# A change to a kernel

A Trainium2 kernel in raw Bass. Each change is traced through the code before it is run; then its result is given, and at the end why.

## The inputs

From the reference program:

~~~python
D_MODEL = 1024
BATCH = 1
SEQ = 512
DEPTH = 1
CHUNK = 64
N_ATTN_HEADS = 8
HEAD_DIM = 64
ATTN_WIDTH = N_ATTN_HEADS * HEAD_DIM
CONV_GROUPS = 8
CONV_WIDTH_CH = 512
CONV_K = 3
Q_BLOCK = 128
FFN_HIDDEN = int(math.ceil(8 * D_MODEL / 3 / 256) * 256)
RMS_EPS = 1e-6
_COLS = [ATTN_WIDTH, ATTN_WIDTH, ATTN_WIDTH, N_ATTN_HEADS,
         CONV_WIDTH_CH, CONV_WIDTH_CH, CONV_WIDTH_CH,
         D_MODEL, D_MODEL]
IN_COLS = sum(_COLS)
_SPLITS = list(np.cumsum(_COLS)[:-1])
N_MIXERS = 2
EXPAND = 2
BRANCH = EXPAND * D_MODEL
EPS = 1e-6
DA_HEAD = 64
DA_HEADS = BRANCH // (2 * DA_HEAD)
DA_VDIM = 2 * DA_HEAD
S5_GROUP = 16
S5_GROUPS = BRANCH // S5_GROUP
S5_STATE = 64
S5_CHUNK = 128
DT_MIN = 1e-3
DT_MAX = 1e-1
_drawn_inputs = setup_inputs
def setup_inputs(seed=0):
    out = dict(first_inputs(seed))
    for name, value in second_inputs(seed + 1).items():
        if name != "x":
            out[name + "_2"] = value
    return out
def setup_inputs(seed=0):
    import zlib
    import numpy as np
    out = dict(_drawn_inputs(seed))
    spreads = {}
    factors = {'l0_norm_g_2': 5.251,
     'l0_q_norm_g_2': 8.0,
     'l0_k_norm_g_2': 8.0,
     'l0_lam_q1_2': 8.0,
     'l0_lam_k1_2': 8.0,
     'l0_lam_q2_2': 38.344,
     'l0_lam_k2_2': 30.376,
     'l0_head_norm_g_2': 25.613}
    for name, (base, spread) in spreads.items():
        noise = np.random.default_rng([zlib.crc32(name.encode()), seed]).standard_normal(out[name].shape)
        drawn = base * np.exp(spread * noise) if base else spread * noise
        out[name] = __import__('jax').numpy.asarray(drawn.astype(out[name].dtype))
    for name, factor in factors.items():
        out[name] = (out[name] * factor).astype(out[name].dtype)
    return out
~~~

## The kernel

This version passes the check below. Parts that the changes do not touch are left out, as marked.

~~~python
from contextlib import ExitStack
import concourse.bass as bass
from concourse import mybir
F32 = mybir.dt.float32
F32R = mybir.dt.float32r
ACT = mybir.ActivationFunctionType
ALU = mybir.AluOpType
AX_X = mybir.AxisListType.X
P = 128
S = 512
D = 1024
TB = S // P
KD = D // P
FF = 2816
KF = FF // P
E2 = 2048
EPS = 1e-6
MASKED = -1e37
H1 = 8
H2 = 16
LAM0 = 0.2
QSEG = [0, 128, 384, 768]
KSEG = [0, 512, 896, 1152]
CAUSAL = 1280
C_Q, C_K, C_V, C_F, C_GB, C_GC, C_HC, C_SC, C_SA = 0, 512, 1024, 1536, 1544, 2056, 2568, 3080, 4104
PJ, SB, TBK = [0, 1, 2, 3], [4, 5], [6, 7]
HI4 = SB + TBK
PROJECTIONS = {"v", "qk", "cv", "gt", "br", "wo", "bo", "gu", "gp", "dn", "pj", "w2"}
BLOCKS = ["B11", "T3", "B21", "T2", "T1", "T4", "B22"]
BANKS = [0, 1, 0, 2, 3, 4, 3]
SUMS = ["T3", "T2", "T1", "T4"]
RING = [2, 3, 6, 7, 0, 1, 4, 5]
LASTJ = 10
class Once:
    def __init__(self, e):
        self.e, self.seen = e, {}
    def wait_ge(self, sem, value):
        if value > self.seen.get(sem.name, 0):
            self.seen[sem.name] = value
            self.e.wait_ge(sem, value)
class Half:
    def __init__(self, nk, nc, parts, special=None):
        self.nk, self.nc, self.parts, self.special = nk, nc, parts, special
        self.step = max(1, 512 // nc)
        self.pool = False
        self.pre = None
        self.cut = 0
        self.done = 0
        self.slot = None
        self.behind = None
        self.last = None
def row_bc(ap, n):
    return ap.rearrange("(a d) -> a d", a=1).to_broadcast([P, n])
def kview(w, k0, nk, c0, ncols):
    return w.rearrange("(k p) n -> p k n", p=P)[:, k0:k0 + nk, c0:c0 + ncols]
def flat(t):
    return t.rearrange("p a b -> p (a b)")
class Weights:
    def __init__(self, A, ot_v):
# ... lines 60 to 69 left out
        for j in range(4):
            for k in (0, 4):
                n = self.add(4, 384, [(P * i, 4, 0, kview(w_in, k, 4, c + P * j, P))
                                      for i, c in enumerate((C_GC, C_HC, C_GB))])
                self.h[n].pool = True
        self.gt = len(self.h)
        wb = A["w_branch"][0]
        for j in range(4):
            self.add(8, 256, [(0, 8, 0, kview(w_in, 0, 8, C_SC + 256 * j, 256))])
            self.add(8, 256, [(0, 8, 0, kview(w_in, 0, 8, C_SA + 256 * j, 256))])
            self.add(8, 256, [(0, 4, 4 * b, kview(wb[b], 0, 4, 256 * j, 256)) for b in range(2)])
        self.wo = len(self.h)
        for c in range(2):
            for k in (0, 4):
                self.add(4, 512, [(0, 4, 0, kview(A["w_out"][0], k, 4, 512 * c, 512))])
        self.mix = len(self.h)
        w_gu, w_dn = A["w_gate_up"][0], A["w_down"][0]
        for j in range(11):
            for k in (0, 4):
                self.add(4, 512, [(256 * i, 4, 0, kview(w_gu, k, 4, FF * i + 256 * j, 256)) for i in range(2)])
        self.dn = len(self.h)
        self.dn_k = [[16, 0, 4, 8, 12, 20], [20, 0, 4, 8, 12, 16]]
        for c in range(2):
            for k in self.dn_k[c]:
                nk = min(4, KF - k)
                self.add(nk, 512, [(0, nk, 0, kview(w_dn, k, nk, 512 * c, 512))])
        self.at = len(self.h)
        w_in2, w_out2 = A["l0_w_in_2"], A["l0_w_out_2"]
        for g in range(8):
            for a in (0, 2):
                for k in (0, 4):
                    self.add(4, 512, [(256 * i, 4, 0, kview(w_in2, k, 4, E2 * (a + i) + 256 * g, 256))
                                      for i in range(2)])
        for g in range(1, 8):
            self.h[self.at + 4 * g + 3].pool = True
        self.boundary(self.mix, "q", "ya2")
        self.h[self.mix].pre = []
        self.boundary(self.at, "gu0", "gu4")
        last = len(self.h) - 1
        self.ot, self.w2 = {}, {}
        for k, special in enumerate(("ot0", "ot1", "ot2")):
            self.ot[k] = self.add(4, 512, [(0, 4, 0, ot_v[4 * k:4 * k + 4].rearrange("h p s -> p h s"))], special)
            self.h[-1].pool = True
            self.w2[0, k] = self.add(4, 512, [(0, 4, 0, kview(w_out2, 4 * k, 4, 0, 512))])
        for c, k in ((1, 0), (1, 1), (1, 2), (0, 3), (1, 3)):
            self.w2[c, k] = self.add(4, 512, [(0, 4, 0, kview(w_out2, 4 * k, 4, 512 * c, 512))])
        self.h[last].pre = [self.ot[0], self.w2[0, 0]]
        self.h[self.w2[0, 0]].pre = [self.ot[1], self.w2[0, 1]]
        self.h[self.w2[0, 1]].pre = [self.ot[2], self.w2[0, 2]]
        for n, h in enumerate(self.h):
            if h.pre is None:
                h.pre = [n + 1]
        count = [0, 0, 0]
        for n, h in enumerate(self.h):
            count[n % 3] += 16 * len(h.parts)
            h.landed = count[n % 3]
    def add(self, nk, nc, parts, special=None):
        self.h.append(Half(nk, nc, parts, special))
        return len(self.h) - 1
    def boundary(self, n, special_b, special_c):
        h = self.h
        h[n - 1].special, h[n].special = special_b, special_c
        for i, pre in enumerate(([n - 3, n - 1], [n - 2, n], [n + 1], [], [n + 2], [])):
            h[n - 4 + i].pre = pre
        h[n + 1].pool = h[n + 2].pool = True
class Order:
    def __init__(self, W):
        self.W, self.steps, self.owners = W, [], []
        self.turns = 0
        self.spare = [SB[0], TBK[0], SB[1], TBK[1], PJ[3]]
        self.whole()
        self.at, self.mm, n = {}, {}, {}
        for s in self.steps:
            n[s[0]] = n.get(s[0], 0) + 1
# ... lines 144 to 150 left out
        self.hi, self.lo = {}, {}
# ... lines 152 to 158 left out
    def put(self, *step):
        self.steps.append(step)
    def split(self, n, upto):
        if n >= len(self.W.h):
            return
        h = self.W.h[n]
        while h.cut < min(upto, h.nk):
            if h.cut == 0 and h.special is None:
                h.slot = len(self.owners) % 2
                h.behind = self.owners[-2] if len(self.owners) >= 2 else None
                self.owners.append(n)
            self.put("split", n, h.cut // h.step)
            h.cut = min(h.cut + h.step, h.nk)
    def unit(self, n, total, nkt, *name):
        h = self.W.h[n]
        for i0 in range(0, nkt, 2):
            self.put(*name, i0)
            h.last = (*name, i0)
            h.done += min(2, nkt - i0)
            for p in h.pre:
                if p < len(self.W.h):
                    self.split(p, -(-4 * self.W.h[p].nk * h.done // (3 * total)))
            if i0 + 2 < nkt:
                yield
    def finish(self, gen):
        for _ in gen:
            pass
    def advance(self, gen, n):
        for _ in range(n):
            next(gen, None)
    def merge(self, a, na, b, nb):
        live, due = True, 0
        for _ in a:
            due += nb
            while live and due >= na:
                due -= na
                live = next(b, b) is not b
        self.finish(b)
    def bank(self):
        self.turns += 1
        return self.spare[self.turns % len(self.spare)]
    def whole(self):
        W, put, finish, advance, merge = self.W, self.put, self.finish, self.advance, self.merge
# ... lines 202 to 256 left out
        for c in range(2):
            for i, k0 in enumerate(W.dn_k[c][:6 - 2 * c]):
                if c == 0 and i < 5:
                    k1 = W.dn_k[0][i + 1]
                    for k in range(k1, min(k1 + 4, KF), 2):
                        put("gs", k)
                n = W.dn + 6 * c + i
                for tb in range(TB):
                    finish(self.unit(n, 4 * W.h[n].nk, W.h[n].nk, "dn", c, i, tb))
        self.waiting = []
        gen = self.proj2(0)
        self.block_end(1, W.dn + 10, gen, (2, 4))
        finish(gen)
        put("ab", 0)
        self.og_wait = []
        for g in range(7):
            merge(self.proj2(g + 1), 32, self.slots(2 * g, 2 * g + 2), 18)
        merge(self.w2_first(), 48, self.last_heads(), 36)
        for c in range(2):
            finish(self.w2_units(c, 3))
    def qk(self, which):
        for a in range(2):
            for j in range(4):
                yield from self.unit(2 + 2 * which + a, 16, 4, "qk", which, a, j)
                if a == 1:
                    self.put("qko", which, j)
                yield
    def conv_and_gates(self):
        n = self.W.cv
        for j in range(4):
            for a in range(2):
                for i in range(3):
                    yield from self.unit(n, 12, 4, "cv", j, a, i)
                    if a == 1:
                        self.put("cvo", j, i)
                    yield
                n += 1
        for i, m in ((0, 0), (0, 1), (1, 0)):
            yield from self.gate(0, i, m)
    def gate(self, j, i, m):
        yield from self.unit(self.W.gt + 3 * j + i, 16, 8, "gt", j, i, m)
        self.put("th", j, i, m)
        yield
    def attn1(self):
        put = self.put
        put("rb", 0, self.bank())
        yield
        put("rb", 1, self.bank())
# ... lines 305 to 327 left out
        put = self.put
# ... lines 329 to 346 left out
    def gate_up(self):
# ... lines 348 to 357 left out
        for j in range(1, LASTJ + 1):
            for p in range(7):
# ... lines 360 to 374 left out
                elif p == 4:
                    self.put("gs", 18)
                    self.split(self.W.dn, 2)
    def proj2(self, g):
        n = self.W.at + 4 * g
        if g == 0:
            order = [(i, tb) for tb in range(TB) for i in range(2)]
        else:
            order = [(i, tb) for i in range(2) for tb in range(TB)]
        for i, tb in order:
            yield from self.unit(n + i, 16, 4, "pj", g, 0, i, tb)
            if i == 1:
                if tb > 0:
                    self.put("qs", g, tb - 1)
                self.put("qn", g, tb)
                self.waiting.append((g, tb))
                if tb >= 2:
                    self.put("qt", *self.waiting.pop(0), self.bank())
            yield
        tail = 0
        for i in range(2):
            for tb in range(TB):
                yield from self.unit(n + 2 + i, 16, 4, "pj", g, 1, i, tb)
                if tail == 0:
                    self.put("qs", g, TB - 1)
                elif tail < 3:
                    self.put("qt", *self.waiting.pop(0), self.bank())
                tail += 1
                if i == 1:
                    self.put("vz", g, tb)
                yield
    def gate2(self, b=None):
        if self.og_wait:
            self.put("ga", self.og_wait.pop(), self.bank() if b is None else b, 0)
    def slot(self, h):
        put = self.put
        now, last, out = h < H2, 1 <= h <= H2, 2 <= h
        b = None
        if now:
            b = self.bank()
            put("s2", h, 0, b, self.bank())
            yield
        self.gate2(b)
        if last:
            put("t2", h - 1, 0, self.bank())
            yield
        if now:
            put("cb", h, 0)
            if h + 1 < H2:
                put("ab", h + 1)
        if last:
            put("t2", h - 1, 1, self.bank())
            yield
        if now:
            put("s2", h, 1, self.bank(), self.bank())
            put("cb", h, 1)
            yield
        if out:
            put("to", h - 2, self.bank())
            yield
        if last:
            put("t2", h - 1, 2, self.bank())
            yield
            put("t2", h - 1, 3, self.bank())
            yield
        if now:
            put("s2", h, 2, self.bank(), self.bank())
            put("cb", h, 2)
            yield
        if last:
            put("p2", h - 1, self.bank())
            self.og_wait.append(h - 1)
        if now:
            put("cb", h, 3)
        if last:
            yield
    def slots(self, a, b):
        for h in range(a, b):
            yield from self.slot(h)
    def last_heads(self):
        yield from self.slot(14)
        self.put("xb")
        yield from self.slot(15)
        yield from self.slot(16)
        yield
        yield
        self.gate2()
        for _ in range(3):
            yield
        self.put("to", 15, self.bank())
        yield
    def w2_units(self, c, k):
        for tb in range(TB):
            yield from self.unit(self.W.w2[c, k], 16, 4, "w2", c, k, tb)
            if k >= 2:
                self.put("yo", c, k, tb)
            yield
    def w2_first(self):
        for c in range(2):
            for k in range(3):
                yield from self.w2_units(c, k)
def build(nc, A, out, x1_d, x2_d, ot_d):
    ot_v = ot_d.rearrange("(h p) s -> h p s", p=P)
# ... lines 478 to 481 left out
    W = Weights(A, ot_v)
    H = W.h
    order = Order(W)
    STEPS, MM = order.steps, order.mm
    with ExitStack() as ctx:
        def sbuf(stack, name, shape, dt=F32):
            return stack.enter_context(nc.sbuf_tensor(name, shape, dt))
        def both(stack, name, shape):
            with ExitStack() as c:
                plain = sbuf(c, f"{name}_f", shape)
            return plain, sbuf(stack, name, shape, F32R)
        def sem(name):
            return ctx.enter_context(nc.semaphore(name))
        ps = [ctx.enter_context(nc.psum_tensor(f"ps{i}", [P, 512], F32)) for i in range(8)]
# ... lines 496 to 556 left out
        qn += [both(att, f"qn{i}", [P, S]) for i in (1, 2)]
        pth2 = sbuf(att, "pth2", [P, CAUSAL], F32R)
        ptl2 = sbuf(att, "ptl2", [P, CAUSAL], F32R)
        ots = [sbuf(att, f"ots{i}", [P, S]) for i in range(2)]
# ... lines 561 to 573 left out
        rq = sbuf(att, "rq", [P, 3, 8])
        hn = sbuf(att, "hn", [P, 8])
        att.close()
        special = {
            "ya": (flat(yah[:, :, :]), flat(yal[:, :, :])), "ya2": (flat(yah[:, :, :]), flat(yal[:, :, :])),
            "k": (flat(kh[:, :, :]), flat(kl[:, :, :])), "q": (flat(qh[:, :, :]), flat(ql[:, :, :])),
            "gu0": (flat(guh[:, 0:4, :]), flat(gul[:, 0:4, :])), "gu4": (flat(guh[:, 4:8, :]), flat(gul[:, 4:8, :])),
            "ot0": (flat(hth[:, 0:4, :]), flat(htl[:, 0:4, :])), "ot1": (flat(hth[:, 4:8, :]), flat(htl[:, 4:8, :])),
            "ot2": (flat(qkh[0][:, :, :]), flat(qkl[0][:, :, :])),
        }
        QK_USED = lambda g: 12 * g + 12
        QBS = [(0, 1), (2,), (3,)]
        behind_special = {
            "ya": None, "k": None, "q": ("mm", H[W.wo - 1].done), "ya2": ("mm", H[W.wo - 1].done),
            "gu0": ("mm", H[W.dn + 7].done), "gu4": ("mm", H[W.dn + 8].done),
            "ot0": ("mm", H[W.at + 30].done), "ot1": ("mm", H[W.at + 31].done), "ot2": ("s2", QK_USED(6)),
        }
        def wide(n):
            h = H[n]
            return special[h.special] if h.special else (whi[h.slot][:, :], wlo[h.slot][:, :])
        def chunk(n, c):
            h = H[n]
            return slice(c * h.step * h.nc, min((c + 1) * h.step, h.nk) * h.nc)
        HTH, HTL = (lambda k: hth[:, k, :]), (lambda k: htl[:, k, :])
        YAH, YAL = (lambda k: yah[:, k, :]), (lambda k: yal[:, k, :])
        YBH, YBL = (lambda k: qh[:, k, :]), (lambda k: ql[:, k, :])
        MGH = lambda k: (kh if k < 4 else vh)[:, k % 4, :]
        MGL = lambda k: (kl if k < 4 else vl)[:, k % 4, :]
        GUH, GUL = (lambda k: guh[:, k, :]), (lambda k: gul[:, k, :])
        def OTH(k):
            return (hth[:, k, :] if k < 8 else qkh[0][:, k - 8, :] if k < 12 else
                    (x12[0][0][:], x12[0][1][:], qkh[1][:, 0, :], qkh[1][:, 1, :])[k - 12])
        def OTL(k):
            return (htl[:, k, :] if k < 8 else qkl[0][:, k - 8, :] if k < 12 else
                    (x12[1][0][:], x12[1][1][:], qkl[1][:, 0, :], qkl[1][:, 1, :])[k - 12])
        mm, hi, lod, lop = sem("mm"), sem("hi"), sem("lo_dve"), sem("lo_pool")
        raw_in = [sem(f"raw_in{i}") for i in range(3)]
        x_in = [sem(f"x_in{i}") for i in range(4)]
# ... lines 612 to 638 left out
        ab_p, s2_pe, max2_d, exp2_a, rec2_d, p1_a, pn2_d, t2_pe, pt2_hi, pt2_lo, p2_pe, oc_a = (
            sem(n) for n in ("ab_p", "s2_pe", "max2_d", "exp2_a", "rec2_d", "p1_a", "pn2_d", "t2_pe", "pt2_hi", "pt2_lo",
                             "p2_pe", "oc_a"))
        ss_pe, hvar_d, hpow_p, og_p, to_pe, ot_d2, ot_hi, ot_lo, yo_d = (
            sem(n) for n in ("ss_pe", "hvar_d", "hpow_p", "og_p", "to_pe", "ot_d2", "ot_hi", "ot_lo", "yo_d"))
        SMALL = 16 * 14
# ... lines 645 to 647 left out
        HT = lambda blk, tb: 8 * blk + 2 * tb + 2
        HT_ALL = lambda blk: 8 * blk + 8
        MG_ALL = 8
        SPLITS = [16, 18, 0, 2, 4, 6, 8, 10, 12, 14, 20]
        GU = lambda k: SPLITS.index(k - k % 2) + 1
        BLOCK = lambda j, p: 7 * (j - 1) + p
        COMB = lambda j, i: 7 * (j - 1) + i
        U2, U3, C22, C21, GU1, C12, GU0 = range(1, 8)
        PRODUCT = lambda j, p: MM["gp", j, p, 3]
        BANK = lambda j, p: RING[(5 * (j - 1) + BANKS[p]) % 8]
# ... lines 658 to 665 left out
        S_LO = [None, 1, None, 2, 3, None, 4]
        def slot_of(j, p):
            s = (first_slot + BLOCK(j, p)) % 4
            cs = slice(1024 * (s % 2), 1024 * (s % 2) + 1024)
            return whi[s // 2][:, cs], wlo[s // 2][:, cs]
        def b_block(j, name):
            n = W.mix + 2 * j + int(name[1]) - 1
            c = 256 * (int(name[2]) - 1)
            return raw[n % 3][:, :].rearrange("p (k n) -> p k n", n=512)[:, :, c:c + 256]
        def t_place(j, name):
            return ts[(4 * (j - 1) + SUMS.index(name)) % 3][:, :, :]
        def block_of(j, p):
            return (b_block if BLOCKS[p][0] == "B" else t_place)(j, BLOCKS[p])
        four = lambda ap: ap.rearrange("p (k n) -> p k n", n=256)
        pair = lambda ap: ap.rearrange("p (k n) -> p k n", n=256)
        MIX_DONE = H[W.mix - 1].done
        DN_DONE = H[W.dn + 11].done
# ... lines 683 to 697 left out
        BO = lambda blk, tb: MM["bo", blk, 1, tb, 2]
        BSQ = lambda blk, tb, i: 12 * blk + (tb + 1 if i == 0 else 4 + 2 * tb + i)
        BVAR = lambda blk, tb, i: 12 * blk + 3 * tb + i
        BPOW = lambda blk, tb, i: 8 * blk + 2 * tb + i
        TG = lambda blk, tb, i: 8 * blk + 2 * tb + 1 + i
        XN = lambda blk, tb: 4 * blk + tb + 1
        RES = lambda blk, tb: 4 * blk + tb + 1
        block = ctx.enter_context(nc.Block())
        @block.tensor
        def _(e):
            pe = Once(e)
            free = {}
            def claim(b):
                for s, v in free.pop(b, ()):
                    pe.wait_ge(s, v)
            def three(n, o, c0, nat, xh, xl, kx, tok, first, last, kts, i0):
                h = H[n]
                wh, wl = wide(n)
                for kt in kts[i0:i0 + 2]:
                    pe.wait_ge(lop if h.pool else lod, order.lo[n, kt // h.step])
                    a, z = first and kt == kts[0], last and kt == kts[-1]
                    k, base = kx + kt - kts[0], kt * h.nc + c0
# ... lines 720 to 732 left out
            EVERY = slice(0, S)
            for s in STEPS:
# ... lines 735 to 811 left out
                elif kind == "rb":
# ... lines 813 to 817 left out
                    e.matmul(ps[b][:, :], l8, ctb[:, 0:S], start=True, stop=False)
                    e.matmul(ps[b][:, :], l8, ctb[:, S:2 * S], start=False, stop=True).then_inc(rb_pe, 1)
                    free[b] = [(bias_d, 4 * h + 4)]
                elif kind == "sc":
# ... lines 822 to 867 left out
                elif kind == "br":
# ... lines 869 to 876 left out
                    three(W.gt + 3 * j + 2, ps[b][:, :], P * m2, False, (YAH, YBH)[i], (YAL, YBL)[i], 0, EVERY, True,
                          True, range(4 * i, 4 * i + 4), i0).then_inc(mm, 1)
                    free[b] = [(mg_d, 3 * (2 * j + m2) + 1 + i)]
                elif kind == "wo":
# ... lines 881 to 888 left out
                elif kind == "bo":
                    blk, i, tb, i0 = a
                    E = ends[blk]
# ... lines 892 to 942 left out
                elif kind == "dn":
# ... lines 944 to 946 left out
                    if i0 == 0:
                        pe.wait_ge(gu_lo, GU(min(k0 + 2, KF - 1)))
                        if i == 0:
                            claim(b)
# ... lines 951 to 979 left out
                        c, qs = P if qb == 1 else 0, slice(P * qb, n)
                        for i in range(3):
                            for m in range(2):
                                r, o = slice(64 * m, 64 * m + 64), ps[(b0, b1)[m]][:, c:c + n]
                                left = (qkl if i == 2 else qkh)[i2][r, hh, qs]
                                right = (qkl if i == 1 else qkh)[i2][r, 2 + hh, 0:n]
                                mark = e.matmul(o, left, right, start=i == 0, stop=i == 2)
                                if i == 2 and qb == QBS[ev][-1]:
                                    mark.then_inc(s2_pe, 1)
                    for m in range(2):
                        free[(b0, b1)[m]] = [(max2_d, 8 * h + 2 * QBS[ev][-1] + m + 1)]
                elif kind == "t2":
                    h, kb, b = a
                    claim(b)
                    for qb in range(kb, TB):
                        pe.wait_ge(pn2_d, 4 * h + qb + 1)
                        m = e.transpose(ps[b][:, P * (qb - kb):P * (qb - kb) + P],
                                        px[2 * (h % 2)][:, QSEG[qb] + P * kb:QSEG[qb] + P * kb + P], ident[:])
                    m.then_inc(t2_pe, 1)
                    free[b] = [(pt2_lo, 4 * h + kb + 1)]
                elif kind == "p2":
                    h, b = a
                    g, vc = h // 2, slice(P * (h % 2), P * (h % 2) + P)
                    claim(b)
                    pe.wait_ge(vz_d, 8 * g + 8)
                    for kb in range(TB):
                        o, ks = ps[b][:, P * kb:S], slice(KSEG[kb], KSEG[kb] + S - P * kb)
                        vhi, vlo = v2h[g % 2][:, kb, vc], v2l[g % 2][:, kb, vc]
                        pe.wait_ge(pt2_lo, 4 * h + kb + 1)
                        e.matmul(o, vhi, pth2[:, ks], start=kb == 0, stop=False)
                        e.matmul(o, vlo, pth2[:, ks], start=False, stop=False)
                        m = e.matmul(o, vhi, ptl2[:, ks], start=False, stop=kb == TB - 1)
                    m.then_inc(p2_pe, 1)
                    free[b] = [(oc_a, 2 * h + 2)]
                elif kind == "ga":
                    h, b, c = a
                    claim(b)
                    pe.wait_ge(oc_a, 2 * h + 2)
                    pe.wait_ge(ones_made, 1)
                    for qb in range(TB):
                        m = e.matmul(ps[b][:, c + qb:c + qb + 1], osq[:, P * qb:P * qb + P], ones[:, 0:1], start=True, stop=True)
                    m.then_inc(ss_pe, 1)
                    free[b] = [(hvar_d, h + 1)]
                elif kind == "to":
                    h, b = a
                    claim(b)
                    pe.wait_ge(og_p, h + 1)
                    for qb in range(TB):
                        m = e.transpose(ps[b][:, P * qb:P * qb + P], og[:, qb, :], ident[:])
                    m.then_inc(to_pe, 1)
                    free[b] = [(ot_d2, h + 1)]
                elif kind == "w2":
                    c, k, tb, i0 = a
                    b = (PJ, HI4)[c][tb] if k == 3 else PJ[tb]
                    if i0 == 0:
                        if k < 3:
                            pe.wait_ge(lop, order.lo[W.ot[k], 3])
                        else:
                            pe.wait_ge(ot_lo, 4)
                        if k in (0, 3):
                            claim(b)
                    three(W.w2[c, k], ps[b][:, :], 0, True, OTH, OTL, 4 * k, slice(P * tb, P * tb + P), k in (0, 3),
                          k >= 2, R4, i0).then_inc(mm, 1)
                    if k == 2:
                        free[b] = [(yo_d, 4 * c + tb + 1)]
        @block.scalar
        def _(e):
            act = Once(e)
            def copy(out, in_, **how):
                return e.activation(out, in_, ACT.Copy, **how)
            e.dma_start(gpre[:], row_bc(A["norm_mix_pre"][0], D)).then_inc(gpre_in, 16)
# ... lines 1051 to 1054 left out
            for s in STEPS:
                kind, a = s[0], s[1:]
                if kind == "split":
# ... lines 1058 to 1060 left out
                    if c == 0:
# ... lines 1062 to 1064 left out
                        elif h.behind is not None:
                            act.wait_ge(mm, h.behind)
                    copy(wide(n)[0][:, cs], raw[n % 3][:, cs]).then_inc(hi, 1)
                elif kind == "normed":
                    tb, = a
# ... lines 1070 to 1080 left out
                elif kind == "vo":
                    tb, = a
                    act.wait_ge(mm, MM["v", 1, tb, 2])
                    copy(vh[:, tb, :], ps[PJ[tb]][:, :]).then_inc(v_hi, 1)
                elif kind == "wf":
                    act.wait_ge(small_in, SMALL)
                    copy(wfh[:], wfr[:]).then_inc(wf_hi, 1)
                    act.wait_ge(ident_made, 1)
                    copy(id8[:], ident[:, 0:H1]).then_inc(id8_made, 1)
                elif kind == "qko":
                    which, j = a
                    act.wait_ge(mm, MM["qk", which, 1, j, 2])
                    if which:
                        act.wait_ge(mm, H[3].done)
                    copy((qh, kh)[which][:, j, :], ps[PJ[j]][:, :], scale=(0.125, 1.0)[which]).then_inc(qk_hi, 1)
                elif kind == "fm":
                    act.wait_ge(fm_pe, 1)
                    copy(cv[0:H1, :], ps[TBK[1]][0:H1, :]).then_inc(ft_a, 1)
                elif kind == "ft":
                    act.wait_ge(f_d, 1)
# ... lines 1101 to 1108 left out
                elif kind == "cum":
                    act.wait_ge(ct_pe, 1)
                    act.wait_ge(ctb_made, 1)
                    copy(cth, ps[TBK[1]][0:H1, :], scale=-1.0).then_inc(ct_hi, 1)
                elif kind == "gains1":
                    act.wait_ge(ht_lo, HT_ALL(0))
                    e.dma_start(gpost[:], row_bc(A["norm_mix_post"][0], D)).then_inc(gpost_in, 16)
                    e.dma_start(gpre[:], row_bc(A["norm_ffn_pre"][0], D)).then_inc(gpre_in, 16)
                elif kind == "cvo":
                    j, t = a
                    if t == 0:
# ... lines 1120 to 1124 left out
                        else:
                            act.wait_ge(ya_lo, j)
                        copy(zt[:, 2:S + 2], ps[PJ[0]][:, :]).then_inc(gc_a, 1)
                    elif t == 2:
                        act.wait_ge(cv_d, 5 * j + 5)
                        copy(yah[:, j, :], cv[:]).then_inc(ya_hi, 1)
                elif kind == "sc":
                    j, ev, b0, b1 = a
# ... lines 1133 to 1138 left out
                elif kind == "dv":
                    j, ev = a
                    for h in (2 * j, 2 * j + 1):
                        for qb in QBS1[ev]:
                            sl, c = sx[h % 2][:, QSEG[qb]:QSEG[qb] + P * (qb + 1)], 4 * (h % 2) + qb
                            act.wait_ge(rec_d, AT1(h, qb))
                            copy(sl, sl, scale=rl[:, c:c + 1]).then_inc(pn_a, 1)
                elif kind == "tu":
                    h, kb, b = a
# ... lines 1148 to 1150 left out
                    act.wait_ge(pv_pe, h)
                    copy(pth[:, KSEG[kb]:KSEG[kb] + n], ps[b][:, 0:n]).then_inc(pt_hi, 1)
                elif kind == "pv":
                    h, b = a
                    j, r = h // 2, slice(64 * (h % 2), 64 * (h % 2) + 64)
                    act.wait_ge(pv_pe, h + 1)
                    act.wait_ge(sc_pe, SC1(h, 2))
                    copy(qh[r, j, :], ps[b][r, :]).then_inc(yb_hi, 1)
                elif kind == "th":
                    j, i, m2 = a
# ... lines 1161 to 1167 left out
                elif kind == "mg":
# ... lines 1169 to 1171 left out
                    act.wait_ge(yb_lo, H1)
                    copy(MGH(k), bt[0][:, 512 * m2:512 * m2 + 512], scale=0.5).then_inc(mg_hi, 1)
                elif kind == "bsq":
                    blk, = a
                    E = ends[blk]
# ... lines 1177 to 1212 left out
                elif kind == "hl":
                    to, i = a
                    act.wait_ge(s_d, (2, 4, 5, 6)[i])
                    copy(sh[to][:, :, :], sl_f[to][:, :, :]).then_inc(s_hi, 1)
                elif kind == "ws":
                    j, p = a
# ... lines 1219 to 1226 left out
                    else:
                        act.wait_ge(mm, H[W.mix - 2 if b < 2 else W.mix + 1].done)
                    copy(four(slot_of(j, p)[0]), block_of(j, p)).then_inc(blk_hi, 1)
                elif kind == "gx":
                    j, p = a
                    o = ps[BANK(j, p)][:, :]
                    if p == 0:
# ... lines 1234 to 1236 left out
                        else:
                            act.wait_ge(gm_d, 2)
                        copy(p1_t, o).then_inc(snap_a, 1)
                    elif p == 2:
                        act.wait_ge(mm, PRODUCT(j, 2))
# ... lines 1242 to 1247 left out
                elif kind == "gs":
# ... lines 1249 to 1253 left out
                    if k >= 2:
                        act.wait_ge(comb_d, COMB(k // 2, GU0))
                    copy(guh[:, k:k + 2, :], gu[:, k:k + 2, :]).then_inc(gu_hi, 1)
                elif kind == "gains2":
                    act.wait_ge(ht_lo, HT_ALL(1))
# ... lines 1259 to 1278 left out
                elif kind == "vz":
# ... lines 1280 to 1284 left out
                    else:
# ... lines 1286 to 1288 left out
                        act.wait_ge(mm, AT1_DONE)
                    copy(v2h[g % 2][:, tb, :], ps[PJ[tb]][:, 0:256]).then_inc(vz_a, 1)
                    e.activation(zs[g % 2][:, tb, :], ps[PJ[tb]][:, 256:512], ACT.Tanh, scale=0.5).then_inc(vz_a, 1)
                elif kind == "s2":
# ... lines 1293 to 1295 left out
                            sl = px[2 * (h % 2) + m][:, QSEG[qb]:QSEG[qb] + P * (qb + 1)]
                            c = 8 * (h % 2) + 2 * qb + m
                            act.wait_ge(max2_d, 8 * h + 2 * qb + m + 1)
                            e.activation(sl, sl, ACT.Exp, bias=nm2[:, c:c + 1], scale=-1.0,
                                         accum_out=ls2[:, c:c + 1]).then_inc(exp2_a, 1)
                elif kind == "cb":
                    h, qb = a
                    c = 8 * (h % 2) + 2 * qb
                    p1 = px[2 * (h % 2) + 1][:, QSEG[qb]:QSEG[qb] + P * (qb + 1)]
                    act.wait_ge(rec2_d, 2 * (4 * h + qb) + 2)
                    copy(p1, p1, scale=rl2[:, c + 1:c + 2]).then_inc(p1_a, 1)
                elif kind == "t2":
                    h, kb, b = a
                    n = S - P * kb
                    act.wait_ge(t2_pe, 4 * h + kb + 1)
                    act.wait_ge(p2_pe, h)
                    act.wait_ge(mm, AT1_DONE)
                    copy(pth2[:, KSEG[kb]:KSEG[kb] + n], ps[b][:, 0:n]).then_inc(pt2_hi, 1)
                elif kind == "p2":
                    h, b = a
                    act.wait_ge(p2_pe, h + 1)
                    act.wait_ge(to_pe, h)
                    act.wait_ge(ot_d2, h)
                    copy(oc[:], ps[b][:, :]).then_inc(oc_a, 1)
                    e.activation(osq[:], ps[b][:, :], ACT.Square).then_inc(oc_a, 1)
                elif kind == "to":
                    h, b = a
                    act.wait_ge(ot_d2, h + 1)
                    if h < 12:
                        e.dma_start(ot_v[h], ots[h % 2][:]).then_inc(ot_out[h % 2], 16)
                    else:
                        if h >= 14:
                            act.wait_ge(s2_pe, QK_USED(7))
                        else:
                            act.wait_ge(qt_pe, 32)
                        copy(OTH(h), ots[h % 2][:]).then_inc(ot_hi, 1)
                elif kind == "xb":
                    for tb in range(TB):
# ... lines 1334 to 1342 left out
        def _(e):
            dve = Once(e)
            def lower(out, src, hi_part):
                return e.tensor_tensor(out, src, hi_part.bitcast(F32), ALU.subtract)
            def lower_scaled(out, src, scale, hi_part):
                return e.scalar_tensor_tensor(out, src, scale, hi_part.bitcast(F32), ALU.mult, ALU.subtract)
            def times_gain(blk, tb, i):
                E = ends[blk]
# ... lines 1351 to 1363 left out
            def scaled(blk, tb):
                E = ends[blk]
                dve.wait_ge(bpow_p, BPOW(blk, tb, 2))
                dve.wait_ge(bsq_a, BSQ(blk, tb, 2))
                dve.wait_ge(gpre_in, 16 * (blk + 2))
                e.scalar_tensor_tensor(E["tms"][tb % 3], E["xs"][tb], st_at(8 * tb + 1), E["gpre"], ALU.mult,
                                       ALU.mult).then_inc(bxn_d, 1)
            for s in STEPS:
                kind, a = s[0], s[1:]
                if kind == "split" and not H[a[0]].pool:
                    n, c = a
                    cs = chunk(n, c)
                    whole_hi, whole_lo = wide(n)
                    dve.wait_ge(hi, order.hi[n, c])
                    lower(whole_lo[:, cs], raw[n % 3][:, cs], whole_hi[:, cs]).then_inc(lod, 1)
                elif kind == "normed":
                    tb, = a
# ... lines 1381 to 1386 left out
                elif kind == "ht":
                    blk, tb = a
                    for i in range(2):
                        b = ([SB, TBK][i][tb % 2], [PJ, HI4][i][tb])[blk > 0]
                        dve.wait_ge(ht_hi, 8 * blk + 2 * tb + i + 1)
                        at = (slice(0, P), slice(4 * i, 4 * i + 4), slice(P * tb, P * tb + P))
                        lower(htl[at], ps[b][:, :].rearrange("p (k t) -> p k t", k=4), hth[at]).then_inc(ht_lo, 1)
                elif kind == "vo":
                    tb, = a
# ... lines 1396 to 1407 left out
                elif kind == "ft":
# ... lines 1409 to 1415 left out
                    dve.wait_ge(f_d, 1)
                    e.scalar_tensor_tensor(logf[:], fx[:], 0.0, fe[:], ALU.min, ALU.subtract).then_inc(f_d, 1)
                elif kind == "lam":
                    dve.wait_ge(small_in, SMALL)
# ... lines 1420 to 1628 left out
                elif kind == "qt":
# ... lines 1630 to 1632 left out
                    for i in range(2):
                        at = (slice(0, P), slice(2 * i, 2 * i + 2), slice(P * tb, P * tb + P))
                        lower_scaled(qkl[g % 2][at], bv[:, 2 * i:2 * i + 2, :], gh[:, 2 + i:3 + i],
                                     qkh[g % 2][at]).then_inc(qk2_lo, 1)
                elif kind == "vz":
                    g, tb = a
# ... lines 1639 to 1641 left out
                    e.scalar_tensor_tensor(z, z, 1.0, ps[PJ[tb]][:, 256:512], ALU.add, ALU.mult).then_inc(vz_d, 1)
                elif kind == "s2":
                    h, ev, b0, b1 = a
                    for qb in QBS[ev]:
                        n = P * (qb + 1)
                        cs, at = slice(QSEG[qb], QSEG[qb] + n), P if qb == 1 else 0
                        for m in range(2):
                            c = 8 * (h % 2) + 2 * qb + m
                            dve.wait_ge(s2_pe, 6 * h + 2 * ev + m + 1)
                            dve.wait_ge(ab_p, h + 1)
                            if h >= 2:
                                if m == 0:
                                    dve.wait_ge(t2_pe, 4 * h - 4)
                                else:
                                    dve.wait_ge(pn2_d, 4 * h - 4)
                            e.tensor_tensor_reduce(
                                out=px[2 * (h % 2) + m][:, cs], in0=ps[(b0, b1)[m]][:, at:at + n],
                                in1=ab[h % 2][:, 384 - P * qb:S], scale=-1.0, scalar=3e38, op0=ALU.add, op1=ALU.min,
                                accum_out=nm2[:, c:c + 1]).then_inc(max2_d, 1)
                elif kind == "cb":
                    h, qb = a
                    k, c = 4 * h + qb, 8 * (h % 2) + 2 * qb
                    cs = slice(QSEG[qb], QSEG[qb] + P * (qb + 1))
                    p0, p1 = px[2 * (h % 2)][:, cs], px[2 * (h % 2) + 1][:, cs]
                    dve.wait_ge(exp2_a, 2 * k + 2)
                    e.reciprocal(rl2[:, c:c + 2], ls2[:, c:c + 2]).then_inc(rec2_d, 1)
                    dve.wait_ge(rec2_d, 2 * k + 1)
                    dve.wait_ge(lam_d, 5)
                    e.tensor_scalar(rl2[:, c + 1:c + 2], rl2[:, c + 1:c + 2], lam[:, 5:6], None,
                                    ALU.mult).then_inc(rec2_d, 1)
                    dve.wait_ge(p1_a, k + 1)
                    e.scalar_tensor_tensor(p0, p0, rl2[:, c:c + 1], p1, ALU.mult, ALU.add).then_inc(pn2_d, 1)
                elif kind == "t2":
                    h, kb, b = a
                    n = S - P * kb
                    cs = slice(KSEG[kb], KSEG[kb] + n)
                    dve.wait_ge(pt2_hi, 4 * h + kb + 1)
                    lower(ptl2[:, cs], ps[b][:, 0:n], pth2[:, cs]).then_inc(pt2_lo, 1)
                elif kind == "ga":
                    h, b, c = a
                    dve.wait_ge(ss_pe, h + 1)
                    dve.wait_ge(to_pe, h)
                    e.tensor_scalar(hn[:, 0:4], ps[b][:, c:c + 4], 1.0 / P, EPS, ALU.mult, ALU.add).then_inc(hvar_d, 1)
                elif kind == "to":
                    h, b = a
                    dve.wait_ge(to_pe, h + 1)
                    dve.wait_ge(oc_a, 2 * h + 1)
                    if 2 <= h < 14:
                        dve.wait_ge(ot_out[h % 2], 16 * (h // 2))
# ... lines 1691 to 1707 left out
        def _(e):
            pool = Once(e)
            def power(t, n):
                return e.tensor_tensor(t, t, neghalf[:, 0:n], ALU.pow)
            e.memset(neghalf[:], -0.5).then_inc(const, 1)
            e.memset(ident[:], 0.0).then_inc(const, 1)
            e.iota(tab[:], pattern=[[1, S]], base=-384, channel_multiplier=-1,
                   allow_small_or_imprecise_dtypes=True).then_inc(const, 1)
            e.memset(ones[:], 1.0).then_inc(ones_made, 1)
            pool.wait_ge(const, 3)
# ... lines 1718 to 1730 left out
            for s in STEPS:
                kind, a = s[0], s[1:]
                if kind == "split" and H[a[0]].pool:
                    n, c = a
                    cs = chunk(n, c)
                    whole_hi, whole_lo = wide(n)
                    pool.wait_ge(hi, order.hi[n, c])
                    e.tensor_tensor(whole_lo[:, cs], raw[n % 3][:, cs], whole_hi[:, cs].bitcast(F32),
                                    ALU.subtract).then_inc(lop, 1)
                elif kind == "normed":
                    tb, = a
# ... lines 1742 to 1802 left out
        def _(e):
            sp = Once(e)
            def load(n):
                h = H[n]
                if n >= 3:
# ... lines 1808 to 1812 left out
                    else:
                        sp.wait_ge(lop if q.pool else lod, order.lo[n - 3, (q.nk - 1) // q.step])
                if n in W.ot.values():
                    for k in range(2):
                        sp.wait_ge(ot_out[k], 16 * (2 * (list(W.ot.values()).index(n)) + 2))
                rv = raw[n % 3][:, 0:h.nk * h.nc].rearrange("p (k n) -> p k n", n=h.nc)
                for c, nk, k0, src in h.parts:
# ... lines 1820 to 1828 left out
            for j in range(3):
                e.dma_start(cwt[:, :, j:j + 1].rearrange("p c a -> p (c a)"),
                            A["conv_w"][0][j].rearrange("(c p) -> p c", p=P),
                            allow_slow_non_contiguous=True).then_inc(small_in, 16)
            for i, name in enumerate(("l0_lam_q1_2", "l0_lam_k1_2", "l0_lam_q2_2", "l0_lam_k2_2")):
                e.dma_start(gains[:, i, :], row_bc(A[name], 64)).then_inc(small_in, 16)
# ... lines 1835 to 1853 left out
NAMES = ["x", "norm_mix_pre", "norm_mix_post", "w_in", "b_f", "conv_w", "w_branch", "w_out", "norm_ffn_pre",
         "norm_ffn_post", "w_gate_up", "w_down", "l0_norm_g_2", "l0_w_in_2", "l0_q_norm_g_2", "l0_k_norm_g_2",
         "l0_lam_q1_2", "l0_lam_k1_2", "l0_lam_q2_2", "l0_lam_k2_2", "l0_head_norm_g_2", "l0_w_out_2"]
def kernel(**inputs):
# ... lines 1858 to 1862 left out
    for name in NAMES:
        a = np.ascontiguousarray(inputs[name])
        arrays[f"in_{name}"] = a
        A[name] = nc.dram_tensor(f"in_{name}", a.shape, F32, kind="ExternalInput").ap()
    out = nc.dram_tensor("out_dram", (1, S, D), F32, kind="ExternalOutput").ap()
    x1_d = nc.dram_tensor("x1_dram", (S, D), F32, kind="Internal").ap()
    x2_d = nc.dram_tensor("x2_dram", (S, D), F32, kind="Internal").ap()
    ot_d = nc.dram_tensor("ot_dram", (E2, S), F32, kind="Internal").ap()
# ... lines 1871 to 1874 left out
~~~

## The check

Each version is built for the chip and then run in the instruction-level simulator with its race detector on. The run must end, and the outputs must be finite and agree with the reference within bounds. A version can fail by a data race, a semaphore race, a deadlock, NaN or inf, wrong values, a read of memory that it has not written, or a refusal by the build. The simulator fills memory that was never written with NaN and refuses most reads of bytes that still belong to an earlier tile.

## Change 1, to the kernel above

~~~diff
--- before.py
+++ after.py
@@ -100,8 +100,6 @@
                 for k in (0, 4):
                     self.add(4, 512, [(256 * i, 4, 0, kview(w_in2, k, 4, E2 * (a + i) + 256 * g, 256))
                                       for i in range(2)])
-        for g in range(1, 8):
-            self.h[self.at + 4 * g + 3].pool = True
         self.boundary(self.mix, "q", "ya2")
         self.h[self.mix].pre = []
         self.boundary(self.at, "gu0", "gu4")
@@ -109,7 +107,6 @@
         self.ot, self.w2 = {}, {}
         for k, special in enumerate(("ot0", "ot1", "ot2")):
             self.ot[k] = self.add(4, 512, [(0, 4, 0, ot_v[4 * k:4 * k + 4].rearrange("h p s -> p h s"))], special)
-            self.h[-1].pool = True
             self.w2[0, k] = self.add(4, 512, [(0, 4, 0, kview(w_out2, 4 * k, 4, 0, 512))])
         for c, k in ((1, 0), (1, 1), (1, 2), (0, 3), (1, 3)):
             self.w2[c, k] = self.add(4, 512, [(0, 4, 0, kview(w_out2, 4 * k, 4, 512 * c, 512))])
@@ -270,8 +267,8 @@
         put("ab", 0)
         self.og_wait = []
         for g in range(7):
-            merge(self.proj2(g + 1), 32, self.slots(2 * g, 2 * g + 2), 18)
-        merge(self.w2_first(), 48, self.last_heads(), 36)
+            merge(self.proj2(g + 1), 32, self.slots(2 * g, 2 * g + 2), 14)
+        merge(self.w2_first(), 48, self.last_heads(), 28)
         for c in range(2):
             finish(self.w2_units(c, 3))
     def qk(self, which):
@@ -414,10 +411,10 @@
             b = self.bank()
             put("s2", h, 0, b, self.bank())
             yield
-        self.gate2(b)
         if last:
             put("t2", h - 1, 0, self.bank())
-            yield
+        self.gate2(b)
+        yield
         if now:
             put("cb", h, 0)
             if h + 1 < H2:
@@ -431,12 +428,9 @@
             yield
         if out:
             put("to", h - 2, self.bank())
-            yield
         if last:
             put("t2", h - 1, 2, self.bank())
-            yield
-            put("t2", h - 1, 3, self.bank())
-            yield
+        yield
         if now:
             put("s2", h, 2, self.bank(), self.bank())
             put("cb", h, 2)
@@ -453,8 +447,12 @@
             yield from self.slot(h)
     def last_heads(self):
         yield from self.slot(14)
+        last = self.slot(15)
+        for _ in range(2):
+            next(last)
+            yield
         self.put("xb")
-        yield from self.slot(15)
+        yield from last
         yield from self.slot(16)
         yield
         yield
@@ -583,6 +581,7 @@
         }
         QK_USED = lambda g: 12 * g + 12
         QBS = [(0, 1), (2,), (3,)]
+        TILES = [[(0, qb) for qb in range(TB)], [(1, qb) for qb in range(1, TB)], [(2, 2), (2, 3), (3, 3)]]
         behind_special = {
             "ya": None, "k": None, "q": ("mm", H[W.wo - 1].done), "ya2": ("mm", H[W.wo - 1].done),
             "gu0": ("mm", H[W.dn + 7].done), "gu4": ("mm", H[W.dn + 8].done),
@@ -989,14 +988,14 @@
                     for m in range(2):
                         free[(b0, b1)[m]] = [(max2_d, 8 * h + 2 * QBS[ev][-1] + m + 1)]
                 elif kind == "t2":
-                    h, kb, b = a
+                    h, i, b = a
                     claim(b)
-                    for qb in range(kb, TB):
+                    for c, (kb, qb) in enumerate(TILES[i]):
                         pe.wait_ge(pn2_d, 4 * h + qb + 1)
-                        m = e.transpose(ps[b][:, P * (qb - kb):P * (qb - kb) + P],
+                        m = e.transpose(ps[b][:, P * c:P * c + P],
                                         px[2 * (h % 2)][:, QSEG[qb] + P * kb:QSEG[qb] + P * kb + P], ident[:])
                     m.then_inc(t2_pe, 1)
-                    free[b] = [(pt2_lo, 4 * h + kb + 1)]
+                    free[b] = [(pt2_lo, 3 * h + i + 1)]
                 elif kind == "p2":
                     h, b = a
                     g, vc = h // 2, slice(P * (h % 2), P * (h % 2) + P)
@@ -1005,7 +1004,7 @@
                     for kb in range(TB):
                         o, ks = ps[b][:, P * kb:S], slice(KSEG[kb], KSEG[kb] + S - P * kb)
                         vhi, vlo = v2h[g % 2][:, kb, vc], v2l[g % 2][:, kb, vc]
-                        pe.wait_ge(pt2_lo, 4 * h + kb + 1)
+                        pe.wait_ge(pt2_lo, 3 * h + min(kb, 2) + 1)
                         e.matmul(o, vhi, pth2[:, ks], start=kb == 0, stop=False)
                         e.matmul(o, vlo, pth2[:, ks], start=False, stop=False)
                         m = e.matmul(o, vhi, ptl2[:, ks], start=False, stop=kb == TB - 1)
@@ -1033,7 +1032,7 @@
                     b = (PJ, HI4)[c][tb] if k == 3 else PJ[tb]
                     if i0 == 0:
                         if k < 3:
-                            pe.wait_ge(lop, order.lo[W.ot[k], 3])
+                            pe.wait_ge(lod, order.lo[W.ot[k], 3])
                         else:
                             pe.wait_ge(ot_lo, 4)
                         if k in (0, 3):
@@ -1305,12 +1304,12 @@
                     act.wait_ge(rec2_d, 2 * (4 * h + qb) + 2)
                     copy(p1, p1, scale=rl2[:, c + 1:c + 2]).then_inc(p1_a, 1)
                 elif kind == "t2":
-                    h, kb, b = a
-                    n = S - P * kb
-                    act.wait_ge(t2_pe, 4 * h + kb + 1)
+                    h, i, b = a
+                    n = P * len(TILES[i])
+                    act.wait_ge(t2_pe, 3 * h + i + 1)
                     act.wait_ge(p2_pe, h)
                     act.wait_ge(mm, AT1_DONE)
-                    copy(pth2[:, KSEG[kb]:KSEG[kb] + n], ps[b][:, 0:n]).then_inc(pt2_hi, 1)
+                    copy(pth2[:, KSEG[i]:KSEG[i] + n], ps[b][:, 0:n]).then_inc(pt2_hi, 1)
                 elif kind == "p2":
                     h, b = a
                     act.wait_ge(p2_pe, h + 1)
@@ -1651,7 +1650,7 @@
                             dve.wait_ge(ab_p, h + 1)
                             if h >= 2:
                                 if m == 0:
-                                    dve.wait_ge(t2_pe, 4 * h - 4)
+                                    dve.wait_ge(t2_pe, 3 * h - 3)
                                 else:
                                     dve.wait_ge(pn2_d, 4 * h - 4)
                             e.tensor_tensor_reduce(
@@ -1672,10 +1671,10 @@
                     dve.wait_ge(p1_a, k + 1)
                     e.scalar_tensor_tensor(p0, p0, rl2[:, c:c + 1], p1, ALU.mult, ALU.add).then_inc(pn2_d, 1)
                 elif kind == "t2":
-                    h, kb, b = a
-                    n = S - P * kb
-                    cs = slice(KSEG[kb], KSEG[kb] + n)
-                    dve.wait_ge(pt2_hi, 4 * h + kb + 1)
+                    h, i, b = a
+                    n = P * len(TILES[i])
+                    cs = slice(KSEG[i], KSEG[i] + n)
+                    dve.wait_ge(pt2_hi, 3 * h + i + 1)
                     lower(ptl2[:, cs], ps[b][:, 0:n], pth2[:, cs]).then_inc(pt2_lo, 1)
                 elif kind == "ga":
                     h, b, c = a
~~~

### Trace

1. Diff in order.
 - `Weights`: `pool = True` goes from halves `at+4g+3` (g=1..7) and from the three `ot` halves. This touches `lod` and `lop`.
 - `whole`: the merge ratios become 14 and 28.
 - `slot`: `ga` moves after `t2 ...,0`. The yields are merged and `t2 ...,3` goes.
 - `last_heads`: `xb` moves to after two yields of slot 15.
 - `TILES` is new.
 - PE `t2`: three tile groups into `ps[b]`, `free` on `pt2_lo` 3h+i+1. PE `p2`: waits `pt2_lo` 3h+min(kb,2)+1. PE `w2`: waits `lod`.
 - ACT `t2`: `pth2`, waits `t2_pe`. DVE `s2`: waits `t2_pe` 3h-3. DVE `t2`: `ptl2`, waits `pt2_hi`.

2. Is each transposed tile where `p2` reads it? Group 0 fills bank columns 0..512 and is copied to `KSEG[0]`=0..512. Group 1 has n=384 and goes to 512..896. Group 2 is (2,2),(2,3),(3,3), n=384, and goes to 896..1280. Its third tile sits at 896+256=1152, which is `KSEG[3]`. `p2` with kb=2 reads 896..1152 (qb 2, 3), and kb=3 reads 1152..1280. The source for (3,3) is `QSEG[3]+384`=1152..1280, inside `CAUSAL`=1280. Each bank use is at most 512 fp32, one 2 KiB bank. The layout matches the old one byte for byte.

3. Semaphore counts. Each `t2` step increments `t2_pe`, `pt2_hi` and `pt2_lo` once, three per head.
 - Head 0 gives 1..3, head 7 gives 22..24, head 15 gives 46..48.
 - `p2` for head 7 waits 22, 23, 24, 24. For head 15 it waits 46, 47, 48, 48.
 - DVE `s2` for head h must follow the reads of head h-2, the last being 3(h-2)+3=3h-3. At h=2 that is 3, at h=15 it is 42.
 - All printed waits on these three semaphores are rewritten. Whether the left-out `xb` lines use one of them is not visible.

4. Are the readers of `px` for head h-2 issued before `s2` of head h? They are in slot h-1, whose three `t2` steps all come before slot h. `pn2_d` 4h+qb+1 is raised by `cb` steps of the slot before the `t2`. For group 2 the largest wait is 4h+4, raised by `cb h,3` at the end of slot h. The order holds.

5. `pth2`/`ptl2` reuse. ACT waits `p2_pe` h before copying, so the matmul chain of head h-1 has finished. DVE's `lower` waits `pt2_hi` 3h+i+1, which follows that. PE reads only after `pt2_lo`. The bank is released on `pt2_lo`, which comes after both the ACT read and the DVE read. ACT and DVE also never read the bank together.

6. `ga` on the bank of `s2`. Slot h takes b0=b, b1, then another bank for `t2 h-1,0`, and then `ga` claims b. If nothing reused b, `free[b]` holds `max2_d` 8h+3. DVE counts qb0 m0, qb0 m1, qb1 m0 as 8h+1, +2, +3, so both reads of b0 are over. If an interleaved `qt` took b, its own `claim` popped that entry and it left its own release behind. Each spare-bank step finishes its accumulation in one step, so no open group is overwritten.

7. Can the new order deadlock? PE, ACT, DVE and Pool all walk `STEPS`, so a wait on work of an earlier or the same step is normally safe. `t2 h-1,0` needs `cb h-1,3` (slot h-1) and `p2_pe` h-1, from `p2 h-2` in slot h-1. `ga` for h-2 needs `oc_a` 2(h-2)+2, also from slot h-1. The DVE part of `ga` waits `to_pe` h-2, met by `to` of head h-3 in slot h-1. These close.

8. What about `xb`? DVE now handles `t2 14,0` before `ga 13`, and that `t2` needs ACT's `pt2_hi`. An ACT wait in `xb` on the gate of head 13, if `xb` stayed before slot 15, would hold ACT in front of that copy. The new `last_heads` does two `next(last)`: the first puts `s2 15,0`, the second puts `t2 14,0` and `ga 13`. `xb` comes after both, so such a wait would have its producers ahead. Its actual waits are left out (lines 1334 to 1342).

9. Pacing. A slot with all flags set now yields 7 times, 14 for two. `proj2` yields 32 times. In `merge` the k-th advance happens when 14t>=32k.
 - `p2 2g-1` is in the 7th advance, t=16.
 - `ga 2g-1` is in the 9th, t=21.
 - `vz g+1,0` reuses `v2h[(g+1)%2]` and `zs[(g+1)%2]`, and is put between yields 25 and 26. Both consumers precede it, so waits of `vz` on them have producers ahead.

 In the last merge slot 14 and slot 15 give 7 each, slot 16 gives 4 and the tail 6, 24 in all. The ratio 28 only sets the pace, and `finish(b)` would drain any rest. The 32 yields of each `proj2` are unaffected.

10. `oc`/`osq` reuse. ACT `p2` of head h waits `to_pe` h. PE runs `ga h-1` before `to h-1`, and the Trainium skill's PSUM page states that MATMULs complete in program order, so the `osq` reads are over. In slot h `ga h-2` still precedes `to h-2`. The final `gate2()` precedes `to 15`.

11. Subtractions moved from Pool to DVE. The DVE branch takes `not H[a[0]].pool`, so the former Pool halves run there with `dve.wait_ge(hi, order.hi[n, c])` and `lod`. `three` and `load` choose between `lop` and `lod` by the flag. The one hard-coded wait, on the `ot` halves, becomes `lod`. An `ot` half has nk=4, step 1, hence chunks 0..3, and `order.lo[W.ot[k], 3]` exists. The construction of `order.lo` is left out in part, though `three` and `load` already treat it as a per-flag count. `boundary` still sets `at+1` and `at+2` to Pool, and those are read through the flag.

12. Are the `ot` destinations free? ACT waits `mm` at `H[at+30].done` for `ot0`, at `H[at+31].done` for `ot1`, and `s2_pe` 84 for `ot2`, which is heads 0..13 at 6 each. DVE writes the low part only after `hi`, so it inherits those waits. `ot2` reads stored heads 8..11, whose `to` steps lie in slots 10..13, ahead of the last merge. The operands are SBUF fp32, the same form DVE already handles for other halves.

13. Weighing. No printed count, column or ordering fails. The riskiest new access is the third tile group, closed by `KSEG[2]+256 == KSEG[3]` together with `pe.wait_ge(pt2_lo, 3 * h + min(kb, 2) + 1)`. The remaining risk is an unseen wait in `xb` or in the bank rotation. The forecast is a pass.

Verdict before the run: it passes the check (chance of passing: 88 in 100).

### Result

The version passed the check. It also gave the right result on a Trainium2 chip.

## Why change 1 passed

A near version deadlocked:

~~~text
DeadlockException: Deadlock detected!
simulate(): machine quiescent with 9 timeline(s) still parked — deadlock:
  Core 0: DVE waits for ACT, ACT waits for PL, PL waits for DVE.
  Core 0: DVE is stuck at I-12992 (TensorTensor, kernel.py:1341): pt2_hi (Sem223) is 42 and must be >= 43. ACT I-10181 (Activation, kernel.py:1044) would add 1, but comes 8 instructions after I-10168, where ACT is stuck; 5 more instructions would add to it.
  Core 0: ACT is stuck at I-10168 (DMACopy, kernel.py:1336): og_p (Sem230) is 13 and must be >= 14. PL I-13618 (TensorTensor, kernel.py:1795) would add 1, but comes 2 instructions after I-13615, where PL is stuck; 2 more instructions would add to it.
[cut]
~~~

From that version to this one:

~~~diff
--- before.py
+++ after.py
@@ -448,6 +448,10 @@
     def last_heads(self):
         yield from self.slot(14)
+        last = self.slot(15)
+        for _ in range(2):
+            next(last)
+            yield
         self.put("xb")
-        yield from self.slot(15)
+        yield from last
         yield from self.slot(16)
         yield
~~~

The place most easily broken is the order of `xb`, `t2 14,0` and `ga 13`. The change moves `self.gate2(b)` after `put("t2", h - 1, 0, self.bank())`, so in slot 15 DVE must finish `t2 14,0` before it reaches `ga 13`. That step waits for `pt2_hi` 3·14+0+1 = 43, raised by ACT's copy.

The near version put `xb` before all of slot 15. Its message shows ACT stuck at a DMACopy with `og_p` 13, needing 14, which is head 13's gate. The DMACopy is likely `xb`'s, whose lines are left out. DVE is stuck with `pt2_hi` at 42, needing 43, and ACT's increment lies behind the DMACopy. Pool waits for DVE, likely on `hvar_d` 14 from `ga 13`; the message does not name that semaphore.

In this version two `next(last)` calls put `s2 15,0`, then `t2 14,0` and `ga 13`, and only then comes `self.put("xb")`. ACT therefore makes the copy first, DVE goes on to `ga 13`, and `og_p` can reach 14. In the kernel before the change `xb` could stand first, because `ga 13` preceded `t2 14,0` on DVE. The rule comes from code and message: an engine's in-order wait must not stand ahead of its own increment that the awaited chain needs.

The trace in hindsight. The forecast was right. Step 8 decided it: it saw that an `xb` wait on head 13's gate, placed before slot 15, would hold ACT in front of the copy that DVE needs, and that the two `next(last)` calls avoid this. Recounted: 43 for head 14's first group, 3h-3 = 42 at h=15, advances at t=16 and t=21, 24 yields in the last merge, and `s2_pe` 84. Step 8 rested on left-out `xb` lines, and step 11 partly on the unprinted build of `order.lo`. The near run now shows a wait for `og_p` 14, and the pass settles the doubts of step 13 about `xb` and the bank rotation. Step 13 ranked the third tile group as riskiest, though the near run failed at `xb`.

To carry over. When steps in a shared order list are swapped, check each cross-engine wait whose awaited chain runs through them: on the waiting engine, every increment that the awaited chain needs must already be ahead of that wait.
